# A change to a kernel

A Trainium2 kernel in Tile. Each change is traced through the code before it is run; then its result is given, and at the end why.

## The reference

~~~python
import math
import jax, jax.numpy as jnp
from jax import lax
import numpy as np
D_MODEL = 1024
BATCH = 1
SEQ = 4096
DEPTH = 1
MIX_WIDTH = D_MODEL
CONV_WIDTH = MIX_WIDTH // 2
ATTN_HEADS = 8
HEAD_DIM = (MIX_WIDTH - CONV_WIDTH) // ATTN_HEADS
ATTN_WIDTH = ATTN_HEADS * HEAD_DIM
CONV_K = 3
DILATED_CONFIGS = ((128, 1), (512, 4), (2048, 16))
Q_BLOCK = 128
NUM_BUCKETS = 32
MAX_DISTANCE = 1024
EPS = 1e-6
NEG = -1e30
kernel_name = "hybrid_shortconv_dilated_attn_block"
def rmsnorm(x, w):
    xf = x.astype(jnp.float32)
    y = xf * lax.rsqrt(jnp.mean(xf * xf, axis=-1, keepdims=True) + EPS)
    return (y * w.astype(jnp.float32)).astype(x.dtype)
def t5_bucket(rel):
    half_b = NUM_BUCKETS // 2
    max_exact = half_b // 2
    ret = jnp.where(rel > 0, half_b, 0)
    n = jnp.abs(rel)
    nf = jnp.maximum(n, 1).astype(jnp.float32)
    large = max_exact + (jnp.log(nf / max_exact) / math.log(MAX_DISTANCE / max_exact)
                         * (half_b - max_exact)).astype(jnp.int32)
    large = jnp.minimum(large, half_b - 1)
    return ret + jnp.where(n < max_exact, n, large)
def dilated_window_attention(q, k, v, rel_bias, window, dilation):
    b, s, nh, dh = q.shape
    half = window // (2 * dilation)
    length = s // dilation
    n_blk = -(-length // Q_BLOCK)
    padded = n_blk * Q_BLOCK
    kb_len = Q_BLOCK + 2 * half
    bd = b * dilation
    def to_residue(t):
        t = t.reshape(b, length, dilation, nh, dh)
        return t.transpose(0, 2, 3, 1, 4).reshape(bd, nh, length, dh)
    qr = jnp.pad(to_residue(q), ((0, 0), (0, 0), (0, padded - length), (0, 0)))
    qr = qr.reshape(bd, nh, n_blk, Q_BLOCK, dh)
    pad_kv = ((0, 0), (0, 0), (half, padded - length + half), (0, 0))
    kr = jnp.pad(to_residue(k), pad_kv)
    vr = jnp.pad(to_residue(v), pad_kv)
    key_idx = jnp.arange(n_blk)[:, None] * Q_BLOCK + jnp.arange(kb_len)[None, :]
    kblk = kr[:, :, key_idx]
    vblk = vr[:, :, key_idx]
    logits = jnp.einsum('bhnqd,bhnkd->bhnqk', qr, kblk,
                        preferred_element_type=jnp.float32) * (dh ** -0.5)
    rel = jnp.arange(kb_len)[None, :] - half - jnp.arange(Q_BLOCK)[:, None]
    band = jnp.abs(rel) <= half
    buckets = t5_bucket(jnp.clip(rel, -half, half) * dilation)
    bias = rel_bias[buckets].astype(jnp.float32).transpose(2, 0, 1)
    key_pos = key_idx - half
    key_ok = (key_pos >= 0) & (key_pos < length)
    mask = band[None, :, :] & key_ok[:, None, :]
    logits = jnp.where(mask[None, None], logits + bias[None, :, None], NEG)
    m = jnp.max(logits, axis=-1, keepdims=True)
    p = jnp.exp(logits - m)
    denom = jnp.sum(p, axis=-1, keepdims=True)
    o = jnp.einsum('bhnqk,bhnkd->bhnqd', p, vblk.astype(jnp.float32)) / denom
    lse = (m + jnp.log(denom))[..., 0]
    o = o.reshape(bd, nh, padded, dh)[:, :, :length]
    o = o.reshape(b, dilation, nh, length, dh).transpose(0, 3, 1, 2, 4).reshape(b, s, nh, dh)
    lse = lse.reshape(bd, nh, padded)[:, :, :length]
    lse = lse.reshape(b, dilation, nh, length).transpose(0, 3, 1, 2).reshape(b, s, nh)
    return o, lse
def short_gated_conv(u, gate_b, gate_c, conv_w, conv_b):
    pad = (CONV_K - 1) // 2
    z = lax.conv_general_dilated(gate_c * u, conv_w[:, None, :].astype(u.dtype),
                                 window_strides=(1,), padding=((pad, pad),),
                                 dimension_numbers=('NWC', 'WIO', 'NWC'),
                                 feature_group_count=CONV_WIDTH)
    return gate_b * (z + conv_b.astype(u.dtype))
def setup_inputs(seed: int = 0) -> dict:
    key = jax.random.key(seed)
    ks = jax.random.split(key, 9)
    proj_cols = 4 * CONV_WIDTH + 4 * ATTN_WIDTH
    x = jax.random.normal(ks[0], (BATCH, SEQ, D_MODEL), jnp.float32)
    norm_w = 1.0 + 0.05 * jax.random.normal(ks[1], (D_MODEL,), jnp.float32)
    w_in = jax.random.normal(ks[2], (D_MODEL, proj_cols), jnp.float32) * D_MODEL ** -0.5
    conv_w = jax.random.normal(ks[3], (CONV_K, CONV_WIDTH), jnp.float32) * CONV_K ** -0.5
    conv_b = 0.01 * jax.random.normal(ks[4], (CONV_WIDTH,), jnp.float32)
    q_norm_w = 1.0 + 0.05 * jax.random.normal(ks[5], (HEAD_DIM,), jnp.float32)
    k_norm_w = 1.0 + 0.05 * jax.random.normal(ks[6], (HEAD_DIM,), jnp.float32)
    rel_bias = 0.5 * jax.random.normal(ks[7], (NUM_BUCKETS, ATTN_HEADS), jnp.float32)
    w_out = jax.random.normal(ks[8], (MIX_WIDTH, D_MODEL), jnp.float32) * MIX_WIDTH ** -0.5
    return {"x": x, "norm_w": norm_w, "w_in": w_in, "conv_w": conv_w, "conv_b": conv_b,
            "q_norm_w": q_norm_w, "k_norm_w": k_norm_w, "rel_bias": rel_bias, "w_out": w_out}
def reference(x, norm_w, w_in, conv_w, conv_b, q_norm_w, k_norm_w, rel_bias, w_out):
    b, s, _ = x.shape
    for _layer in range(DEPTH):
        h = rmsnorm(x, norm_w)
        proj = jnp.einsum('bsd,de->bse', h, w_in)
        c, a = CONV_WIDTH, ATTN_WIDTH
        splits = [c, 2 * c, 3 * c, 4 * c, 4 * c + a, 4 * c + 2 * a, 4 * c + 3 * a]
        u, g_b, g_c, z_conv, q, k, v, z_attn = jnp.split(proj, splits, axis=-1)
        y_conv = short_gated_conv(u, g_b, g_c, conv_w, conv_b) * jax.nn.silu(z_conv)
        q = rmsnorm(q.reshape(b, s, ATTN_HEADS, HEAD_DIM), q_norm_w)
        k = rmsnorm(k.reshape(b, s, ATTN_HEADS, HEAD_DIM), k_norm_w)
        v = v.reshape(b, s, ATTN_HEADS, HEAD_DIM)
        outs, lses = [], []
        for window, dilation in DILATED_CONFIGS:
            o_i, lse_i = dilated_window_attention(q, k, v, rel_bias, window, dilation)
            outs.append(o_i)
            lses.append(lse_i)
        mix = jax.nn.softmax(jnp.stack(lses, axis=0), axis=0)
        o = jnp.einsum('gbsh,gbshd->bshd', mix, jnp.stack(outs, axis=0))
        y_attn = o.reshape(b, s, ATTN_WIDTH).astype(x.dtype) * jax.nn.silu(z_attn)
        y = jnp.concatenate([y_conv, y_attn], axis=-1)
        x = x + jnp.einsum('bse,ed->bsd', y, w_out)
    return x
_drawn_inputs = setup_inputs
def setup_inputs(seed=0):
    import zlib
    import numpy as np
    out = dict(_drawn_inputs(seed))
    spreads = {}
    factors = {'conv_b': 8.0, 'q_norm_w': 8.0, 'k_norm_w': 8.0, 'rel_bias': 3.227}
    for name, (base, spread) in spreads.items():
        noise = np.random.default_rng([zlib.crc32(name.encode()), seed]).standard_normal(out[name].shape)
        drawn = base * np.exp(spread * noise) if base else spread * noise
        out[name] = __import__('jax').numpy.asarray(drawn.astype(out[name].dtype))
    for name, factor in factors.items():
        out[name] = (out[name] * factor).astype(out[name].dtype)
    return out
~~~

## The kernel

This version passes the check below. Parts that the changes do not touch are left out, as marked.

~~~python
import math
from contextlib import ExitStack
import concourse.bass as bass
import concourse.tile as tile
from concourse import mybir
from concourse._compat import with_exitstack
import concourse._compat as _compat
def _warn_once_fixed(msg, *args, **kwargs):
    kwargs.pop("level", None)
_compat.warn_once_per_call_stack = _warn_once_fixed
_compat.log.warn_once_per_call_stack = _warn_once_fixed
F32 = mybir.dt.float32
F32R = mybir.dt.float32r
F16 = mybir.dt.float16
I32 = mybir.dt.int32
AF = mybir.ActivationFunctionType
OP = mybir.AluOpType
AX = mybir.AxisListType
PSUM = bass.MemoryType.PSUM
DRAM = bass.MemoryType.DRAM
S = 4096
D = 1024
WC = 4 * D
H = 8
DH = 64
KT = D // 128
NT = S // 128
DILS = (1, 4, 16)
HALF = 64
NBK = 32
EPS = 1e-6
RW = 2 * (DH + 2)
P_SCALE = 16384.0
V_SCALE = 1024.0
QK_SCALE = 1024.0
BIG = 3.0e38
VEC = 383
def dap(t, off, dims):
    return bass.AP(tensor=t.tensor, offset=t.offset + off, ap=[list(d) for d in dims])
@with_exitstack
def tile_hybrid_block(
# ... lines 42 to 47 left out
    conv_b: bass.AP,
    q_norm_w: bass.AP,
    k_norm_w: bass.AP,
    rel_bias: bass.AP,
    w_out: bass.AP,
    onehot: bass.AP,
    out: bass.AP,
):
# ... lines 56 to 59 left out
    dram = ctx.enter_context(tc.tile_pool(name="dram", bufs=1, space=DRAM))
    hT_d = [dram.tile([128, KT, 256], F32, name=f"hT{c}") for c in range(16)]
    qs_d = dram.tile([H, 128, S], F16, name="qs_d")
    ks_d = dram.tile([H, 128, S], F16, name="ks_d")
    v_d = dram.tile([S, H, 128], F16, name="v_d")
    sz_d = dram.tile([S, 512], F32, name="sz_d")
    y_d = dram.tile([4, 128, S], F32, name="y_d")
    o_d = [dram.tile([S, 4, RW], F32, name=f"o_d{g}") for g in range(3)]
    vec_d = dram.tile([H, 3, VEC], F32, name="vec_d")
    bv_d = dram.tile([H, 3, 128, VEC], F32, name="bv_d")
    consts = ctx.enter_context(tc.tile_pool(name="consts", bufs=1))
    wpool = ctx.enter_context(tc.tile_pool(name="wpool", bufs=1))
    stage = [None]
    def bank(n, shape, dt=F32):
        return ps.tile(shape, dt, name=f"bank{n % 8}")
    identf = consts.tile([128, 128], F32, name="identf")
    ident16 = consts.tile([128, 128], F16, name="ident16")
    alpha = consts.tile([128, 1], F32, name="alpha")
    cvec = consts.tile([128, DH], F32, name="cvec")
    cw = consts.tile([128, 4, 4], F32, name="cw")
    wh = [wpool.tile([128, 512], F32R, name=f"wh{i}") for i in range(16)]
    wl = [wpool.tile([128, 512], F32R, name=f"wl{i}") for i in range(16)]
    hbh = [wpool.tile([128, KT, 256], F32R, name=f"hbh{i}") for i in range(2)]
    hbl = [wpool.tile([128, KT, 256], F32R, name=f"hbl{i}") for i in range(2)]
    def split(hi, lo, src, hi_eng, lo_eng):
        if len(hi.shape) == 3 and len(src.shape) == 2:
            src = src.rearrange("p (a b) -> p a b", a=hi.shape[1])
        if hi_eng is nc.scalar:
            nc.scalar.activation(hi, src, AF.Copy)
        else:
            hi_eng.tensor_copy(hi, src)
        lo_eng.tensor_tensor(lo, src, hi.bitcast(F32), op=OP.subtract)
    def stage_in(src):
        st = stage[0].tile([128, 512], F32, name="wst")
        nc.sync.dma_start(st if len(src.ap) == 2 else st.rearrange("p (a b) -> p a b", a=src.ap[1][1]), src)
        return st
    def w_tasks(pieces, ahead=3):
        got = {}
        def dma(n):
            got[n] = stage_in(pieces[n][2])
        def spl(n):
            hi, lo, _, he, le = pieces[n]
            split(hi, lo, got.pop(n), he, le)
        tasks = [lambda n=n: dma(n) for n in range(ahead)]
        for n in range(len(pieces)):
            tasks.append(lambda n=n: spl(n))
            if n + ahead < len(pieces):
                tasks.append(lambda n=n: dma(n + ahead))
        return tasks
    def spaced(tasks, first, gap):
        out = tasks[:4] + [lambda: None] * first
        for n, task in enumerate(tasks[4:]):
            out.append(task)
            if n % 2 or n > 7:
                out += [lambda: None] * gap
        return out
    def run_tasks(tasks, n=None):
        for _ in range(len(tasks) if n is None else min(n, len(tasks))):
            tasks.pop(0)()
    def conv_w_pieces(sweep, g):
        pieces = []
        for kt in range(KT):
            src = dap(w_in, kt * 128 * WC + (2 * sweep + g) * 128, [[WC, 128], [512, 4], [1, 128]])
            pieces.append((wh[g * 8 + kt], wl[g * 8 + kt], src,
                           *((nc.scalar, nc.gpsimd if kt % 2 else nc.vector) if sweep == 0 else (nc.scalar if kt % 2 else nc.vector, nc.gpsimd))))
        return pieces
    def w_out_pieces(g):
        pieces = []
        for i in range(8 * g, 8 * g + 8):
            kt, j = i // 2, i % 2
            src = w_out[kt * 128:(kt + 1) * 128, j * 512:(j + 1) * 512]
            pieces.append((wh[i], wl[i], src, nc.scalar, nc.gpsimd if i % 2 else nc.vector))
        return pieces
    phA = ExitStack()
    stage[0] = phA.enter_context(tc.tile_pool(name="stageA", bufs=4))
    pa = phA.enter_context(tc.tile_pool(name="pa", bufs=1))
    ps = ctx.enter_context(tc.tile_pool(name="ps", bufs=1, space=PSUM))
    wh2 = [pa.tile([128, 512], F32R, name=f"wh2_{i}") for i in range(16)]
    wl2 = [pa.tile([128, 512], F32R, name=f"wl2_{i}") for i in range(16)]
    vinv = pa.tile([128, 512], F32, name="vinv")
    mhalf = pa.tile([128, H], F32, name="mhalf")
    nc.vector.memset(mhalf, -0.5)
    XT = {}
    def load_x(t):
        XT[t] = pa.tile([128, D], F32, name="xt", bufs=2)
        nc.sync.dma_start(XT[t], xf[t * 128:(t + 1) * 128, :])
    load_x(0)
    nwc = pa.tile([128, KT], F32, name="nwc")
    nc.sync.dma_start(nwc, dap(norm_w, 0, [[1, 128], [128, KT]]))
    cq = pa.tile([128, 3, DH], F32, name="cq")
    nc.sync.dma_start(cq[:, 0, :], dap(q_norm_w, 0, [[0, 128], [1, DH]]))
    nc.sync.dma_start(cq[:, 1, :], dap(k_norm_w, 0, [[0, 128], [1, DH]]))
    jp = pa.tile([128, 128], I32, name="wk", bufs=3)
    nc.gpsimd.iota(jp, pattern=[[1, 128]], base=0, channel_multiplier=-1)
    nc.vector.tensor_scalar(identf, jp, 0.0, None, op0=OP.is_equal)
    nc.vector.tensor_copy(ident16, identf)
    ones = pa.tile([128, 128], F32R, name="ones")
    nc.vector.tensor_scalar(ones, jp, 0.0, 1.0, op0=OP.mult, op1=OP.add)
    def w_in_piece(cg, kt):
        return w_in[kt * 128:(kt + 1) * 128, cg * 512:(cg + 1) * 512]
    def w_in_tasks(cg, hi, lo):
        return w_tasks([(hi[kt], lo[kt], w_in_piece(cg, kt), nc.scalar, nc.vector) for kt in range(KT)])
    def rsqrt1(ss, n, scale, tag):
        ms = pa.tile([128, n], F32, name="rs_m" + tag, bufs=4)
        r0 = pa.tile([128, n], F32, name="rs_r" + tag, bufs=4)
        nc.vector.tensor_scalar(ms, ss, scale, EPS, op0=OP.mult, op1=OP.add)
        nc.gpsimd.tensor_tensor(r0, ms, mhalf[:, :n], op=OP.pow)
        return ms, r0
    def rsqrt2(rs, mul):
        ms, r0 = rs
        tt = pa.tile(ms.shape, F32, name=f"rs_t{ms.shape[1]}", bufs=2)
        nc.vector.tensor_tensor(tt, r0, r0, op=OP.mult)
        nc.vector.tensor_tensor(tt, tt, ms, op=OP.mult)
        nc.vector.tensor_scalar(tt, tt, -0.5 * mul, 1.5 * mul, op0=OP.mult, op1=OP.add)
        nc.vector.tensor_tensor(r0, r0, tt, op=OP.mult)
        return r0
    HT = {}
    RX = {}
    def stats1(t):
        sq = pa.tile([128, D], F16, name="xsq")
        ss = pa.tile([128, 1], F32, name="ssx", bufs=2)
        nc.scalar.activation(sq, XT[t], AF.Square, accum_out=ss)
        RX[t] = rsqrt1(ss, 1, 1.0 / D, "x")
    def stats2(t):
        nc.vector.tensor_scalar(XT[t], XT[t], rsqrt2(RX.pop(t), 1.0), None, op0=OP.mult)
    def x_transpose(t):
        half = slice((t % 2) * 128, (t % 2) * 128 + 128)
        hi, lo = hbh[(t // 2) % 2][:, :, half], hbl[(t // 2) % 2][:, :, half]
        for g in range(2):
            p = bank(4 + g, [128, 4, 128])
            h32 = pa.tile([128, 4, 128], F32, name="h32", bufs=3)
            for k in range(4):
                kt = 4 * g + k
                nc.tensor.transpose(p[:, k, :], XT[t][:, kt * 128:(kt + 1) * 128], identf)
            s = slice(4 * g, 4 * g + 4)
            nc.vector.tensor_tensor(h32, p, nwc[:, s, None].to_broadcast([128, 4, 128]), op=OP.mult)
            nc.scalar.activation(hi[:, s], h32, AF.Copy)
            nc.gpsimd.tensor_tensor(lo[:, s], h32, hi[:, s].bitcast(F32), op=OP.subtract)
            nc.sync.dma_start(hT_d[t // 2][:, s, half], h32)
        HT[t] = (hi, lo)
    def mm(ts, j, hi_w, lo_w, between=None):
        out = [bank(j + n, [128, 512]) for n in range(len(ts))]
        for kt in range(KT):
            for p, t in zip(out, ts):
                hi, lo = HT[t]
                nc.tensor.matmul(p, hi[:, kt, :], hi_w[kt], start=kt == 0, stop=False)
                nc.tensor.matmul(p, hi[:, kt, :], lo_w[kt], start=False, stop=False)
                nc.tensor.matmul(p, lo[:, kt, :], hi_w[kt], start=False, stop=kt == KT - 1)
            for task in (between or {}).get(kt, ()):
                task()
        return out
    Q16 = {}
    PQ = {}
    def post_qk1(t, which, p):
        sq = pa.tile([128, 512], F32, name="wk", bufs=3)
        nc.scalar.activation(sq, p, AF.Square)
        ss = pa.tile([128, H], F32, name="ssq", bufs=2)
        nc.vector.tensor_reduce(ss, sq.rearrange("p (h d) -> p h d", h=H), axis=AX.X, op=OP.add)
        PQ[t, which] = (p, rsqrt1(ss, H, 1.0 / DH, "q"))
    def post_qk2(t, which, buf=None):
        p, rs = PQ.pop((t, which))
        r = rsqrt2(rs, 1.0 if which == "q" else QK_SCALE)
        qn = pa.tile([128, H, DH], F32, name="wk", bufs=3)
        nc.vector.tensor_tensor(qn, p.rearrange("p (h d) -> p h d", h=H),
                                r[:, :, None].to_broadcast([128, H, DH]), op=OP.mult)
        if which == "q":
            nc.vector.tensor_tensor(qn, qn, cvec[:, None, :].to_broadcast([128, H, DH]), op=OP.mult)
        q16 = pa.tile([128, H, 128], F16, name="h16" + (buf or which))
        nc.scalar.activation(q16[:, :, 0:DH], qn, AF.Copy)
        nc.vector.tensor_tensor(q16[:, :, DH:128], qn, q16[:, :, 0:DH], op=OP.subtract)
        Q16[t, which] = q16
    def stacks(t, which):
        p = bank(6 + (which == "k"), [128, H, 128], F16)
        q16 = Q16.pop((t, which))
        for h in range(H):
            nc.tensor.transpose(p[:, h, :], q16[:, h, :], ident16)
        e = pa.tile([128, H, 128], F16, name="ste", bufs=2)
        nc.scalar.activation(e, p, AF.Copy)
        dst = qs_d if which == "q" else ks_d
        nc.sync.dma_start(dap(dst, t * 128, [[S, 128], [128 * S, H], [1, 128]]), e)
    def post_v(t, p):
        v16 = pa.tile([128, H, 128], F16, name="h16v")
        v32 = pa.tile([128, 512], F32, name="wk", bufs=3)
        nc.vector.tensor_tensor(v32, p, vs, op=OP.mult)
        pv = v32.rearrange("p (h d) -> p h d", h=H)
        nc.scalar.activation(v16[:, :, 0:DH], pv, AF.Copy)
        nc.vector.tensor_tensor(v16[:, :, DH:128], pv, v16[:, :, 0:DH], op=OP.subtract)
        nc.sync.dma_start(v_d[t * 128:(t + 1) * 128], v16)
    def post_z(t, p):
        sz = pa.tile([128, 512], F32, name="wk", bufs=3)
        nc.scalar.activation(sz, p, AF.Tanh, scale=0.5)
        nc.vector.scalar_tensor_tensor(sz, sz, 1.0, p, op0=OP.add, op1=OP.mult)
        nc.gpsimd.tensor_tensor(sz, sz, vinv, op=OP.mult)
        nc.sync.dma_start(sz_d[t * 128:(t + 1) * 128], sz)
    vs = pa.tile([128, 512], F32, name="vs")
    def w_v_tasks():
        got = {}
        def dma(n):
            got[n] = stage_in(w_in_piece(6, n))
        def spl(n):
            st = got.pop(n)
            nc.scalar.activation(wl2[8 + n], st, AF.Abs, scale=nwc[:, n:n + 1])
            split(wh2[n], wl2[n], st, nc.scalar, nc.vector)
        def fin():
            pcs = bank(7, [128, 512])
            for n in range(KT):
                nc.tensor.matmul(pcs, ones, wl2[8 + n], start=n == 0, stop=n == KT - 1)
            nc.vector.tensor_scalar(vinv, pcs, 1e-30, None, op0=OP.max)
            nc.vector.reciprocal(vs, vinv)
            nc.vector.tensor_scalar(vs, vs, V_SCALE, None, op0=OP.mult)
            nc.vector.tensor_scalar(vinv, vinv, 0.5 / (V_SCALE * P_SCALE), None, op0=OP.mult)
        tasks = [lambda n=n: dma(n) for n in range(3)]
        for n in range(KT):
            tasks.append(lambda n=n: spl(n))
            if n + 3 < KT:
                tasks.append(lambda n=n: dma(n + 3))
        return tasks + [fin]
    rb = pa.tile([NBK + 1, H], F32, name="rb")
    ria = pa.tile([128, 1], F32, name="ria")
    OH = {}
    def bias_load(g):
        if g == 0:
            nc.vector.memset(rb, 1.0)
            nc.sync.dma_start(rb[0:NBK, :], rel_bias)
        OH[g] = pa.tile([128, 512], F32, name="wk", bufs=3)
        nc.sync.dma_start(OH[g][0:NBK + 1, 0:VEC], onehot[:, g, :])
    def bias_rows(g):
        if g == 0:
            nc.vector.reciprocal(ria, alpha)
        oh = OH.pop(g)
        bv = pa.tile([128, 512], F32, name="wk", bufs=3)
        p = bank(4, [128, 512])
        nc.tensor.matmul(p[0:H, 0:VEC], rb, oh[0:NBK + 1, 0:VEC], start=True, stop=True)
        nc.vector.tensor_scalar(bv[0:H, 0:VEC], p[0:H, 0:VEC], ria[0:H, :], BIG, op0=OP.mult, op1=OP.min)
        nc.sync.dma_start(vec_d[:, g, :], bv[0:H, 0:VEC])
    def bias_copies(g):
        nc.sync.dma_start(dap(bv_d, g * 128 * VEC, [[3 * 128 * VEC, H], [VEC, 128], [1, VEC]]),
                          dap(vec_d, g * VEC, [[3 * VEC, H], [0, 128], [1, VEC]]))
    def first_chunk_pieces():
        pieces = []
        for g in range(4):
            s = slice(2 * g, 2 * g + 2)
            pieces.append((hbh[0][:, s], hbl[0][:, s], hT_d[0][:, s], nc.scalar, nc.vector))
        return pieces
    def taps():
        for j in range(3):
            nc.sync.dma_start(cw[:, :, j], dap(conv_w, j * 512, [[1, 128], [128, 4]]))
        nc.sync.dma_start(cw[:, :, 3], dap(conv_b, 0, [[1, 128], [128, 4]]))
    def gains():
        nc.vector.scalar_tensor_tensor(cq[:, 2, :], cq[:, 0, :], -0.125, cq[:, 1, :], op0=OP.mult, op1=OP.mult)
        cab = pa.tile([128, DH], F32, name="cab")
        nc.vector.scalar_tensor_tensor(cab, cq[:, 2, :], -1.0, cq[:, 2, :], op0=OP.mult, op1=OP.max)
        cm = pa.tile([128, 2], F32, name="cm")
        nc.vector.tensor_reduce(cm[:, 0:1], cab, axis=AX.X, op=OP.max)
        nc.vector.tensor_scalar(cm[:, 0:1], cm[:, 0:1], 1e-30, None, op0=OP.max)
        nc.vector.tensor_scalar(alpha, cm[:, 0:1], 1.0 / (QK_SCALE * QK_SCALE), None, op0=OP.mult)
        nc.vector.reciprocal(cm[:, 1:2], cm[:, 0:1])
        nc.vector.tensor_scalar(cvec, cq[:, 2, :], cm[:, 1:2], QK_SCALE, op0=OP.mult, op1=OP.mult)
    WQ, WK, WV, WZ = (wh[0:8], wl[0:8]), (wh[8:16], wl[8:16]), (wh2[0:8], wl2[0:8]), (wh2[8:16], wl2[8:16])
    load_x(1)
    tq = w_in_tasks(4, *WQ)
    run_tasks(tq, 3)
    stats1(0)
    stats1(1)
    stats2(0)
    x_transpose(0)
    stats2(1)
    x_transpose(1)
    run_tasks(tq)
    pq = mm((0, 1), 0, *WQ)
    run_tasks(w_in_tasks(5, *WK))
    pk = mm((0, 1), 2, *WK)
    load_x(2)
    load_x(3)
    tv = w_v_tasks()
    run_tasks(tv, 5)
    post_qk1(0, "q", pq[0])
    post_qk1(1, "q", pq[1])
    gains()
    run_tasks(tv, 4)
    post_qk2(0, "q")
    run_tasks(tv, len(tv) - 1)
    pv = mm((0, 1), 4, *WV)
    post_qk2(1, "q", "v")
    run_tasks(tv)
    stacks(0, "q")
    tz = w_in_tasks(7, *WZ)
    run_tasks(tz, 5)
    post_qk1(0, "k", pk[0])
    post_qk1(1, "k", pk[1])
    stats1(2)
    run_tasks(tz, 4)
    post_qk2(0, "k")
    stats2(2)
    run_tasks(tz)
    stacks(1, "q")
    pz = mm((0, 1), 0, *WZ)
    post_qk2(1, "k", "q")
    post_v(0, pv[0])
    post_v(1, pv[1])
    stacks(0, "k")
    x_transpose(2)
    stacks(1, "k")
    stats1(3)
    stats2(3)
    pq = mm((2,), 2, *WQ)[0]
    post_z(0, pz[0])
    post_z(1, pz[1])
    for t in range(2, NT - 2):
        post_qk1(t, "q", pq)
        x_transpose(t + 1)
        load_x(t + 2)
        post_qk2(t, "q")
        pk = mm((t,), 1, *WK)[0]
        if 6 <= t < 9:
            bias_load(t - 6)
        post_qk1(t, "k", pk)
        stats1(t + 2)
        pv = mm((t,), 2, *WV)[0]
        stacks(t, "q")
        post_qk2(t, "k")
        stats2(t + 2)
        post_v(t, pv)
        pz = mm((t,), 3, *WZ)[0]
        post_z(t, pz)
        if t + 1 < NT - 2:
            pq = mm((t + 1,), 0, *WQ)[0]
        else:
            break
        stacks(t, "k")
        if 6 <= t < 9:
            bias_rows(t - 6)
# ... lines 392 to 395 left out
        if t == 13:
            nc.vector.tensor_scalar(cw, cw, 0.5, None, op0=OP.mult)
    a, b = NT - 2, NT - 1
    tw = w_tasks(first_chunk_pieces() + conv_w_pieces(0, 0) + conv_w_pieces(0, 1), 4)
    run_tasks(tw, 4)
    x_transpose(b)
    nxt = lambda: run_tasks(tw, 2)
    between = {n: [nxt] for n in range(8)}
    between[0] = [lambda: stacks(a - 1, "k")]
    pq = mm((a, b), 0, *WQ, between)
    between = {n: [nxt] for n in range(8)}
    between[0] = [lambda: post_qk1(a, "q", pq[0]), lambda: post_qk1(b, "q", pq[1])]
    between[2].append(lambda: post_qk2(a, "q"))
    between[4].append(lambda: post_qk2(b, "q", "v"))
    pk = mm((a, b), 2, *WK, between)
    between = {n: [nxt] for n in range(8)}
    between[0] = [lambda: post_qk1(a, "k", pk[0]), lambda: post_qk1(b, "k", pk[1]), lambda: stacks(a, "q")]
    between[2].append(lambda: stacks(b, "q"))
    between[2].append(lambda: post_qk2(a, "k"))
    between[4].append(lambda: post_qk2(b, "k", "q"))
    pv = mm((a, b), 4, *WV, between)
    run_tasks(tw)
    between = {0: [lambda: post_v(a, pv[0])], 2: [lambda: stacks(a, "k")], 3: [lambda: post_v(b, pv[1])],
               4: [lambda: stacks(b, "k")]}
    pz = mm((a, b), 0, *WZ, between)
    post_z(a, pz[0])
    post_z(b, pz[1])
    phA.close()
    phB = ExitStack()
    stage[0] = phB.enter_context(tc.tile_pool(name="stageB", bufs=4))
    pb = phB.enter_context(tc.tile_pool(name="pb", bufs=1))
    CO, XR, Y, YC, YA, PR = {}, {}, {}, {}, {}, {}
    def y_src(t):
        return dap(y_d, t * 128, [[S, 128], [128 * S, 4], [1, 128]])
    def y_piece(t):
        at = (slice(None), slice(4 * (t // 2), 4 * (t // 2) + 4), slice((t % 2) * 128, (t % 2) * 128 + 128))
        YC[t] = (hbh[0][at], hbl[0][at])
        return (*YC[t], y_src(t), nc.scalar, nc.gpsimd)
    def conv_half(t, j):
        hi, lo = YC[t]
        PR[t, j] = p = bank((2 * t + j) % 6, [128, 512])
        for kt in range(4):
            w_h, w_l = wh[2 * kt + j], wl[2 * kt + j]
            nc.tensor.matmul(p, hi[:, kt, :], w_h, start=kt == 0, stop=False)
            nc.tensor.matmul(p, hi[:, kt, :], w_l, start=False, stop=False)
            yield
            nc.tensor.matmul(p, lo[:, kt, :], w_h, start=False, stop=False)
            yield
    def y_transpose(t):
        ya = Y.pop(t)
        YA[t] = p = bank(6 + t % 2, [128, 4, 128])
        for j in range(4):
            nc.tensor.transpose(p[:, j, :], ya[:, 2 * j:2 * j + 2, :], identf)
    def join(t, ot, sz, tiles):
        nm, dn = ot[:, :, :, DH], ot[:, :, :, DH + 1]
        mn, w, dd, den, *a = tiles
        mn, den = mn[:, 0], den[:, 0]
        nc.vector.tensor_tensor(mn, nm[:, 0], nm[:, 1], op=OP.min)
        nc.vector.tensor_tensor(mn, mn, nm[:, 2], op=OP.min)
        nc.vector.tensor_tensor(w, mn[:, None, :].to_broadcast([128, 3, H]), nm, op=OP.subtract)
        nc.scalar.activation(w, w, AF.Exp)
        nc.vector.tensor_tensor(dd, w, dn, op=OP.mult)
        nc.vector.tensor_tensor(den, dd[:, 0], dd[:, 1], op=OP.add)
        nc.vector.tensor_tensor(den, den, dd[:, 2], op=OP.add)
        nc.vector.reciprocal(mn, den)
        nc.vector.tensor_tensor(w, w, mn[:, None, :].to_broadcast([128, 3, H]), op=OP.mult)
        for g in range(3):
            eng = nc.gpsimd if g == 2 else nc.vector
            eng.tensor_tensor(a[g], ot[:, g, :, 0:DH], w[:, g, :, None].to_broadcast([128, H, DH]), op=OP.mult)
        nc.vector.tensor_tensor(a[0], a[0], a[1], op=OP.add)
        nc.vector.tensor_tensor(a[0], a[0], a[2], op=OP.add)
# ... lines 467 to 469 left out
    def c_first():
# ... lines 471 to 476 left out
        sm = pb.tile([128, 256], F32, name="cu")
        tiles, at = [], 0
        for n in (1, 3, 3, 1):
            tiles.append(sm[:, at:at + n * H].rearrange("p (n h) -> p n h", n=n))
            at += n * H
        for g in range(3):
            ja = stage[0].tile([128, 512], F32, name="wst") if g == 2 else pb.tile([128, 2, 256], F32, name="hb32", bufs=2)
            ja = ja if g == 2 else ja.rearrange("p a b -> p (a b)")
            tiles.append(ja.rearrange("p (h e) -> p h e", h=H))
        first["args"] = (0, ot, m2[:, 0:512], tiles)
    HP = {}
    def load_h(n, g):
        if n < 32:
            h32 = pb.tile([128, 2, 256], F32, name="hb32", bufs=2)
            nc.sync.dma_start(h32, hT_d[n % 16][:, 2 * g:2 * g + 2])
            HP[n, g] = h32
    def split_h(n, g):
        if n < 32:
            s = slice(2 * g, 2 * g + 2)
            split(hbh[n % 2][:, s], hbl[n % 2][:, s], HP.pop((n, g)), nc.vector, nc.gpsimd)
    MB, GB = {}, {}
    bg = []
    todo = []
    def conv_tail(c, cg, m, gt):
        w = 257 if c == 15 else 256
        cc = ctile("cc", 257, 2)
        k = cw[:, cg, :]
        a = 1 if c == 0 else 0
        t0 = c * 256 - 1
        def f0():
            nc.vector.tensor_scalar(cc[:, :w], m[:, 0:w], k[:, 0:1], k[:, 3:4], op0=OP.mult, op1=OP.add)
        def f1():
            nc.vector.scalar_tensor_tensor(cc[:, :w], m[:, 1:1 + w], k[:, 1:2], cc[:, :w], op0=OP.mult, op1=OP.add)
        def f2():
            nc.vector.scalar_tensor_tensor(cc[:, :w], m[:, 2:2 + w], k[:, 2:3], cc[:, :w], op0=OP.mult, op1=OP.add)
            nc.gpsimd.tensor_tensor(cc[:, :w], cc[:, :w], gt[:, :w], op=OP.mult)
        def f3():
            nc.sync.dma_start(y_d[cg, :, t0 + a:t0 + w], cc[:, a:w])
        return [f0, f1, f2] + [lambda: None] * 10 + [f3]
    load_h(1, 0)
    load_h(1, 1)
    early = {}
    for name, w, bufs in (("mb0", 259, 2), ("gb0", 257, 2), ("cu", 256, 1), ("ct", 256, 1), ("cc", 257, 2)):
        early[name] = pb.tile([128, w], F32, name=name, bufs=bufs)
    def ctile(name, w, bufs=1):
        return early.pop(name) if name in early else pb.tile([128, w], F32, name=name, bufs=bufs)
    def conv_gen():
        ne = 0
        for n in range(32):
            sweep, c = divmod(n, 16)
            hi, lo = hbh[n % 2], hbl[n % 2]
            for g in range(2):
                cg = 2 * sweep + g
                m = ctile(f"mb{g}", 259, 2)
                gt = ctile(f"gb{g}", 257, 2)
                if c == 0:
                    if g == 1:
                        run_tasks(bg)
                    nc.vector.memset(m[:, 0:2], 0.0)
                    nc.vector.memset(gt[:, 0:1], 0.0)
# ... lines 537 to 541 left out
                MB[g], GB[g] = m, gt
                cu = ct = None
                for e, j in enumerate((0, 2, 3, 1)):
                    p = bank((2, 0, 1)[ne % 3], [128, 256])
                    ne += 1
                    for kt in range(KT):
                        wj = slice(j * 128, j * 128 + 128)
                        w_h, w_l = wh[g * 8 + kt][:, wj], wl[g * 8 + kt][:, wj]
                        nc.tensor.matmul(p, w_h, hi[:, kt, :], start=kt == 0, stop=False)
                        nc.tensor.matmul(p, w_h, lo[:, kt, :], start=False, stop=False)
                        nc.tensor.matmul(p, w_l, hi[:, kt, :], start=False, stop=kt == KT - 1)
                        if kt < KT - 1:
                            yield
                    if j == 0:
# ... lines 556 to 559 left out
                    elif j == 3:
                        ct = ctile("ct", 256)
                        nc.scalar.activation(ct, p, AF.Tanh, scale=0.5)
                        nc.vector.scalar_tensor_tensor(ct, ct, 1.0, p, op0=OP.add, op1=OP.mult)
                    else:
                        nc.vector.tensor_tensor(gt[:, 1:257], p, ct, op=OP.mult)
                        todo.extend(conv_tail(c, cg, m, gt))
                    if g == 0:
                        split_h(n + 1, e)
                        load_h(n + 1 + (e + 2) // 4, (e + 2) % 4)
                    yield
                if c == 15:
                    run_tasks(bg)
                    pieces = conv_w_pieces(1, g) if sweep == 0 else w_out_pieces(g)
                    bg.extend(spaced(w_tasks(pieces, 4), 6, 1))
                if n == 30 and g == 1:
                    bg.extend(spaced(w_tasks([y_piece(t) for t in range(4)], 4), 6, 1))
        c_first()
        for t, j in ((0, 0), (0, 1), (1, 0)):
            yield from conv_half(t, j)
    dense = conv_gen()
    state = dict(done=False, owed=0.0)
    def fill(n):
        state["owed"] += n
        while state["owed"] >= 1.0 and not state["done"]:
            state["owed"] -= 1.0
            if bg:
                bg.pop(0)()
            if todo:
                todo.pop(0)()
            try:
                next(dense)
            except StopIteration:
                state["done"] = True
    qs = [pb.tile([128, S], F16, name=f"qs{i}") for i in range(2)]
    ks = [pb.tile([128, S], F16, name=f"ks{i}") for i in range(2)]
    kx = [pb.tile([128, S], F16, name=f"kx{i}") for i in range(2)]
    bt = pb.tile([128, 4, 2, 256], F32, name="bt")
    def b_slot(pr, g):
        return 3 if pr == 3 and g == 1 else g
    def load_bias(pr, g):
        for i in range(2):
            nc.sync.dma_start(bt[:, b_slot(pr, g), i, :], dap(bv_d, ((2 * pr + i) * 3 + g) * 128 * VEC + 127, [[VEC - 1, 128], [1, 256]]))
    def load_stacks(pr, a, b):
        c = slice(a, b)
        for i in range(2):
            h = 2 * pr + i
            nc.sync.dma_start(qs[i][:, c], qs_d[h, :, c])
            nc.sync.dma_start(ks[i][:, c], ks_d[h, :, c])
            nc.sync.dma_start(kx[i][0:64, c], ks_d[h, 64:128, c])
            nc.sync.dma_start(kx[i][64:128, c], ks_d[h, 0:64, c])
    VR = H * 128
    def v_rows(pr, tok, dims):
        return dap(v_d, tok * VR + pr * 256, dims)
    def load_v(pr, g, grp):
        d = DILS[g]
        vt = pb.tile([128, 12, 256], F16, name="vt", bufs=2)
# ... lines 617 to 654 left out
    VT, OT, ST = {}, {}, {}
    def cols(d, r, a, n):
        return slice(r + d * a, r + d * (a + n - 1) + 1, d)
    def qk(u):
        U = units[u]
        if U["b"] == 0:
            OT[U["gi"]] = pb.tile([128, 8, 2, DH + 2], F32, name="ot", bufs=2)
        p = bank(3 if u % 2 else 6, [128, 2, 256])
        qc, kc = cols(U["d"], U["r"], U["q0"], 128), cols(U["d"], U["r"], U["k0"], U["kn"])
        for i in range(2):
            nc.tensor.matmul(p[:, i, 0:U["kn"]], qs[i][:, qc], ks[i][:, kc], start=True, stop=False)
            nc.tensor.matmul(p[:, i, 0:U["kn"]], qs[i][:, qc], kx[i][:, kc], start=False, stop=True)
        ST[u] = p
    def logits(u):
        U = units[u]
        ot, kn, p = OT[U["gi"]], U["kn"], ST[u]
        L = pb.tile([128, 2, 256], F32, name="L", bufs=3)
        for i in range(2):
            nc.vector.tensor_tensor_reduce(
                out=L[:, i, 0:kn], in0=p[:, i, 0:kn], in1=bt[:, b_slot(U["pr"], U["g"]), i, U["b0"]:U["b0"] + kn],
                scale=alpha, scalar=BIG, op0=OP.add, op1=OP.min, accum_out=ot[:, U["b"], i, DH:DH + 1])
        ST[u] = L
    def exps(u):
        U = units[u]
        ot, kn, b, L = OT[U["gi"]], U["kn"], U["b"], ST[u]
        for i in range(2):
            nc.scalar.activation(L[:, i, 0:kn], L[:, i, 0:kn], AF.Exp, scale=-1.0,
                                 bias=ot[:, b, i, DH:DH + 1], accum_out=ot[:, b, i, DH + 1:DH + 2])
    def tr(u):
        L = ST[u]
        p = bank(4 if u % 2 else 7, [128, 2, 2, 128])
        for j, c0 in enumerate(units[u]["cut"]):
            for i in range(2):
                nc.tensor.transpose(p[:, j, i, :], L[:, i, c0:c0 + 128], identf)
        ST[u] = p
    def p_hi(u):
        hi = pb.tile([128, 2, 2, 128], F16, name="ph", bufs=2)
        nc.scalar.activation(hi, ST[u], AF.Copy, scale=P_SCALE)
        ST[u] = (ST[u], hi)
    def p_lo(u):
        p, hi = ST[u]
        lo = pb.tile([128, 2, 2, 128], F16, name="pl", bufs=2)
        nc.vector.scalar_tensor_tensor(lo, p, P_SCALE, hi, op0=OP.mult, op1=OP.subtract)
        ST[u] = (hi, lo)
    def av(u):
        U = units[u]
        hi, lo = ST.pop(u)
# ... lines 702 to 714 left out
    def o_sum(u):
        U = units[u]
        ot = OT[U["gi"]]
        o = ot[:, U["b"], :, 0:DH]
        nc.vector.tensor_tensor(o, o, ST.pop(u)[:, :, 0:DH], op=OP.add)
    def o_store(gi):
        U = units[8 * gi]
# ... lines 722 to 736 left out
    NU = len(units)
# ... lines 738 to 744 left out
    for u in range(NU):
        U = units[u]
# ... lines 747 to 801 left out
    pc = ctx.enter_context(tc.tile_pool(name="pc", bufs=1))
    def c_load(t):
        r = slice(t * 128, (t + 1) * 128)
        ot = pc.tile([128, 3, H, DH + 2], F32, name="co", bufs=3)
        for g in range(3):
            nc.sync.dma_start(ot[:, g].rearrange("p h e -> p (h e)"), o_d[g][r].rearrange("p a e -> p (a e)"))
        sz = pc.tile([128, 512], F32, name="csz", bufs=3)
        nc.sync.dma_start(sz, sz_d[r])
        CO[t] = (ot, sz)
    def xr_load(t):
        XR[t] = pc.tile([128, D], F32, name="cxr", bufs=4)
        nc.sync.dma_start(XR[t], xf[t * 128:(t + 1) * 128])
    def y_load(t):
        Y[t] = pc.tile([128, 4, 128], F32, name="cyc", bufs=3)
        nc.sync.dma_start(Y[t], y_src(t))
    def conv_part(t):
        hi = pc.tile([128, 4, 128], F32R, name="ych", bufs=3)
        lo = pc.tile([128, 4, 128], F32R, name="ycl", bufs=3)
        split(hi, lo, Y.pop(t), nc.scalar, nc.gpsimd)
        YC[t] = (hi, lo)
    def join_tiles():
        return ([pc.tile([128, n, H], F32, name=f"jn{i}", bufs=2) for i, n in enumerate((1, 3, 3, 1))]
                + [pc.tile([128, H, DH], F32, name=f"ja{g}", bufs=2) for g in range(3)])
    def y_split(t):
        p = YA.pop(t)
        hi = pc.tile([128, 4, 128], F32R, name="yah", bufs=2)
        lo = pc.tile([128, 4, 128], F32R, name="yal", bufs=2)
        split(hi, lo, p, nc.scalar, nc.vector)
        YA[t] = (hi, lo)
    def attn_half(t):
        res = pc.tile([128, D], F32, name="res", bufs=2)
        hi, lo = YA.pop(t)
# ... lines 834 to 887 left out
_INS = ['x', 'norm_w', 'w_in', 'conv_w', 'conv_b', 'q_norm_w', 'k_norm_w', 'rel_bias', 'w_out']
_OUTS = [((1, 4096, 1024), 'float32')]
def kernel(**inputs):
# ... lines 891 to 898 left out
    for name, a in named:
        arrays[f"in_{name}_dram"] = a
        args.append(nc.dram_tensor(f"in_{name}_dram", a.shape, _mybir.dt.from_np(a.dtype), kind="ExternalInput").ap())
    for i, (shape, dtype) in enumerate(_OUTS):
        dt = _mybir.dt.from_np(_np.dtype(dtype))
        args.append(nc.dram_tensor(f"out_{i}_dram", shape, dt, kind="ExternalOutput").ap())
# ... lines 905 to 907 left out
    got = tuple(r.results[0][f"out_{i}_dram"] for i in range(len(_OUTS)))
    return got[0]
~~~

## The check

Each version is built for the chip and then run in the instruction-level simulator with its race detector on. The run must end, and the outputs must be finite and agree with the reference within bounds. A version can fail by a data race, a semaphore race, a deadlock, NaN or inf, wrong values, a read of memory that it has not written, or a refusal by the build. The simulator fills memory that was never written with NaN and refuses most reads of bytes that still belong to an earlier tile. Tile gives a tile its slot at its first write; tiles of one tag take their slots in the order in which the code first writes them, while other ready work may be reordered; a deadlock over slots is found when the kernel is built.

## Change 1, to the kernel above

~~~diff
--- before.py
+++ after.py
@@ -146,9 +146,7 @@
     load_x(0)
     nwc = pa.tile([128, KT], F32, name="nwc")
     nc.sync.dma_start(nwc, dap(norm_w, 0, [[1, 128], [128, KT]]))
-    cq = pa.tile([128, 3, DH], F32, name="cq")
-    nc.sync.dma_start(cq[:, 0, :], dap(q_norm_w, 0, [[0, 128], [1, DH]]))
-    nc.sync.dma_start(cq[:, 1, :], dap(k_norm_w, 0, [[0, 128], [1, DH]]))
+    load_x(1)
     jp = pa.tile([128, 128], I32, name="wk", bufs=3)
     nc.gpsimd.iota(jp, pattern=[[1, 128]], base=0, channel_multiplier=-1)
     nc.vector.tensor_scalar(identf, jp, 0.0, None, op0=OP.is_equal)
@@ -157,8 +155,6 @@
     nc.vector.tensor_scalar(ones, jp, 0.0, 1.0, op0=OP.mult, op1=OP.add)
     def w_in_piece(cg, kt):
         return w_in[kt * 128:(kt + 1) * 128, cg * 512:(cg + 1) * 512]
-    def w_in_tasks(cg, hi, lo):
-        return w_tasks([(hi[kt], lo[kt], w_in_piece(cg, kt), nc.scalar, nc.vector) for kt in range(KT)])
     def rsqrt1(ss, n, scale, tag):
         ms = pa.tile([128, n], F32, name="rs_m" + tag, bufs=4)
         r0 = pa.tile([128, n], F32, name="rs_r" + tag, bufs=4)
@@ -182,7 +178,7 @@
         RX[t] = rsqrt1(ss, 1, 1.0 / D, "x")
     def stats2(t):
         nc.vector.tensor_scalar(XT[t], XT[t], rsqrt2(RX.pop(t), 1.0), None, op0=OP.mult)
-    def x_transpose(t):
+    def x_transpose(t, eng=nc.gpsimd):
         half = slice((t % 2) * 128, (t % 2) * 128 + 128)
         hi, lo = hbh[(t // 2) % 2][:, :, half], hbl[(t // 2) % 2][:, :, half]
         for g in range(2):
@@ -194,19 +190,21 @@
             s = slice(4 * g, 4 * g + 4)
             nc.vector.tensor_tensor(h32, p, nwc[:, s, None].to_broadcast([128, 4, 128]), op=OP.mult)
             nc.scalar.activation(hi[:, s], h32, AF.Copy)
-            nc.gpsimd.tensor_tensor(lo[:, s], h32, hi[:, s].bitcast(F32), op=OP.subtract)
+            eng.tensor_tensor(lo[:, s], h32, hi[:, s].bitcast(F32), op=OP.subtract)
             nc.sync.dma_start(hT_d[t // 2][:, s, half], h32)
         HT[t] = (hi, lo)
-    def mm(ts, j, hi_w, lo_w, between=None):
+    def mm(ts, j, hi_w, lo_w, between=None, run=1):
         out = [bank(j + n, [128, 512]) for n in range(len(ts))]
-        for kt in range(KT):
-            for p, t in zip(out, ts):
+        for k0 in range(0, KT, run):
+            for n, (p, t) in enumerate(zip(out, ts)):
                 hi, lo = HT[t]
-                nc.tensor.matmul(p, hi[:, kt, :], hi_w[kt], start=kt == 0, stop=False)
-                nc.tensor.matmul(p, hi[:, kt, :], lo_w[kt], start=False, stop=False)
-                nc.tensor.matmul(p, lo[:, kt, :], hi_w[kt], start=False, stop=kt == KT - 1)
-            for task in (between or {}).get(kt, ()):
-                task()
+                for kt in range(k0, k0 + run):
+                    nc.tensor.matmul(p, hi[:, kt, :], hi_w[kt], start=kt == 0, stop=False)
+                    nc.tensor.matmul(p, hi[:, kt, :], lo_w[kt], start=False, stop=False)
+                    nc.tensor.matmul(p, lo[:, kt, :], hi_w[kt], start=False, stop=kt == KT - 1)
+                    if n == len(ts) - 1:
+                        for task in (between or {}).get(kt, ()):
+                            task()
         return out
     Q16 = {}
     PQ = {}
@@ -252,28 +250,32 @@
         nc.gpsimd.tensor_tensor(sz, sz, vinv, op=OP.mult)
         nc.sync.dma_start(sz_d[t * 128:(t + 1) * 128], sz)
     vs = pa.tile([128, 512], F32, name="vs")
-    def w_v_tasks():
+    def w_steps():
+        W = ((4, wh[0:8], wl[0:8]), (5, wh[8:16], wl[8:16]), (6, wh2[0:8], wl2[0:8]), (7, wh2[8:16], wl2[8:16]))
+        pieces = [(cg, kt, hi[kt], lo[kt]) for cg, hi, lo in W for kt in range(KT)]
         got = {}
         def dma(n):
-            got[n] = stage_in(w_in_piece(6, n))
-        def spl(n):
+            if n < len(pieces):
+                got[n] = stage_in(w_in_piece(*pieces[n][:2]))
+        def step(n):
+            cg, kt, hi, lo = pieces[n]
             st = got.pop(n)
-            nc.scalar.activation(wl2[8 + n], st, AF.Abs, scale=nwc[:, n:n + 1])
-            split(wh2[n], wl2[n], st, nc.scalar, nc.vector)
-        def fin():
-            pcs = bank(7, [128, 512])
-            for n in range(KT):
-                nc.tensor.matmul(pcs, ones, wl2[8 + n], start=n == 0, stop=n == KT - 1)
-            nc.vector.tensor_scalar(vinv, pcs, 1e-30, None, op0=OP.max)
-            nc.vector.reciprocal(vs, vinv)
-            nc.vector.tensor_scalar(vs, vs, V_SCALE, None, op0=OP.mult)
-            nc.vector.tensor_scalar(vinv, vinv, 0.5 / (V_SCALE * P_SCALE), None, op0=OP.mult)
-        tasks = [lambda n=n: dma(n) for n in range(3)]
+            if cg == 6:
+                nc.scalar.activation(wl2[8 + kt], st, AF.Abs, scale=nwc[:, kt:kt + 1])
+            split(hi, lo, st, nc.scalar, nc.gpsimd if n % 3 == 2 and n > 8 else nc.vector)
+            dma(n + 4)
+        for n in range(4):
+            dma(n)
+        return [lambda n=n: step(n) for n in range(len(pieces))]
+    def v_sums():
+        pcs = bank(7, [128, 512])
         for n in range(KT):
-            tasks.append(lambda n=n: spl(n))
-            if n + 3 < KT:
-                tasks.append(lambda n=n: dma(n + 3))
-        return tasks + [fin]
+            nc.tensor.matmul(pcs, ones, wl2[8 + n], start=n == 0, stop=n == KT - 1)
+        nc.vector.tensor_scalar(vinv, pcs, 1e-30, None, op0=OP.max)
+    def v_scales():
+        nc.vector.reciprocal(vs, vinv)
+        nc.vector.tensor_scalar(vs, vs, V_SCALE, None, op0=OP.mult)
+        nc.vector.tensor_scalar(vinv, vinv, 0.5 / (V_SCALE * P_SCALE), None, op0=OP.mult)
     rb = pa.tile([NBK + 1, H], F32, name="rb")
     ria = pa.tile([128, 1], F32, name="ria")
     OH = {}
@@ -316,53 +318,49 @@
         nc.vector.reciprocal(cm[:, 1:2], cm[:, 0:1])
         nc.vector.tensor_scalar(cvec, cq[:, 2, :], cm[:, 1:2], QK_SCALE, op0=OP.mult, op1=OP.mult)
     WQ, WK, WV, WZ = (wh[0:8], wl[0:8]), (wh[8:16], wl[8:16]), (wh2[0:8], wl2[0:8]), (wh2[8:16], wl2[8:16])
-    load_x(1)
-    tq = w_in_tasks(4, *WQ)
-    run_tasks(tq, 3)
+    tw = w_steps()
+    cq = pa.tile([128, 3, DH], F32, name="cq")
+    nc.sync.dma_start(cq[:, 0, :], dap(q_norm_w, 0, [[0, 128], [1, DH]]))
+    nc.sync.dma_start(cq[:, 1, :], dap(k_norm_w, 0, [[0, 128], [1, DH]]))
+    step = lambda: run_tasks(tw, 1)
     stats1(0)
     stats1(1)
     stats2(0)
-    x_transpose(0)
+    x_transpose(0, nc.vector)
+    run_tasks(tw, 2)
     stats2(1)
-    x_transpose(1)
-    run_tasks(tq)
-    pq = mm((0, 1), 0, *WQ)
-    run_tasks(w_in_tasks(5, *WK))
-    pk = mm((0, 1), 2, *WK)
+    run_tasks(tw, 2)
+    x_transpose(1, nc.vector)
+    run_tasks(tw, 4)
+    pq = mm((0, 1), 0, *WQ, {kt: [step] for kt in range(KT)}, 4)
+    between = {kt: [step] for kt in range(KT)}
+    between[0].append(lambda: post_qk1(0, "q", pq[0]))
+    between[1].append(lambda: post_qk1(1, "q", pq[1]))
+    between[2].append(gains)
+    between[3].append(lambda: post_qk2(0, "q"))
+    between[5].append(lambda: post_qk2(1, "q", "v"))
+    pk = mm((0, 1), 2, *WK, between)
     load_x(2)
     load_x(3)
-    tv = w_v_tasks()
-    run_tasks(tv, 5)
-    post_qk1(0, "q", pq[0])
-    post_qk1(1, "q", pq[1])
-    gains()
-    run_tasks(tv, 4)
-    post_qk2(0, "q")
-    run_tasks(tv, len(tv) - 1)
-    pv = mm((0, 1), 4, *WV)
-    post_qk2(1, "q", "v")
-    run_tasks(tv)
-    stacks(0, "q")
-    tz = w_in_tasks(7, *WZ)
-    run_tasks(tz, 5)
-    post_qk1(0, "k", pk[0])
-    post_qk1(1, "k", pk[1])
-    stats1(2)
-    run_tasks(tz, 4)
-    post_qk2(0, "k")
-    stats2(2)
-    run_tasks(tz)
-    stacks(1, "q")
-    pz = mm((0, 1), 0, *WZ)
-    post_qk2(1, "k", "q")
-    post_v(0, pv[0])
-    post_v(1, pv[1])
-    stacks(0, "k")
-    x_transpose(2)
-    stacks(1, "k")
-    stats1(3)
-    stats2(3)
-    pq = mm((2,), 2, *WQ)[0]
+    between = {kt: [step] for kt in range(KT)}
+    between[0] += [lambda: post_qk1(0, "k", pk[0]), lambda: stacks(0, "q")]
+    between[1].append(lambda: post_qk1(1, "k", pk[1]))
+    between[2].append(lambda: stacks(1, "q"))
+    between[3].append(lambda: post_qk2(0, "k"))
+    between[5].append(lambda: post_qk2(1, "k", "q"))
+    v_sums()
+    pv = mm((0, 1), 0, *WV, between)
+    between = {kt: [step] for kt in range(KT)}
+    between[0].append(lambda: stacks(0, "k"))
+    between[1].append(lambda: stats1(2))
+    between[2].append(lambda: stats2(2))
+    between[3] += [lambda: x_transpose(2), v_scales]
+    between[4] += [lambda: stacks(1, "k"), lambda: stats1(3)]
+    between[5].append(lambda: post_v(0, pv[0]))
+    between[6].append(lambda: stats2(3))
+    between[7].append(lambda: post_v(1, pv[1]))
+    pz = mm((0, 1), 2, *WZ, between)
+    pq = mm((2,), 0, *WQ)[0]
     post_z(0, pz[0])
     post_z(1, pz[1])
     for t in range(2, NT - 2):
~~~

### Trace

1. The hunks in the diff's order.
- `cq` and its two DMAs move below `w_steps()`; `load_x(1)` (tag `xt`, bufs=2) moves up. `w_in_tasks` goes.
- `x_transpose` gains `eng` for the `lo` subtraction into `hbl`.
- `mm` gains `run`, which blocks the kt loop per bank.
- `w_v_tasks` becomes `w_steps` (32 pieces, tag `wst`, bufs=4), `v_sums` (bank 7) and `v_scales` (`vs`, `vinv`).
- The prologue is reordered: pq banks 0,1; pk 2,3; pv 0,1 (was 4,5); pz 2,3 (was 0,1); pq of tile 2 bank 0 (was 2). The helpers run from `between`.

2. Names. Does anything printed still call `w_in_tasks`, `w_v_tasks`, `tq`, `tv` or `tz`? Every printed use is replaced. The partly omitted lines 392 to 395 and others cannot be checked for this. The default `eng=nc.gpsimd` is evaluated at the def, after `nc.vector.memset(mhalf, -0.5)` already used `nc`. `step` looks up `tw` when called; `tw` is rebound only after the main loop, where `nxt` is used instead.

3. `mm` with run=4, ts=(0,1). k0=0: n=0 issues kt 0..3 on bank 0, then n=1 issues kt 0..3 on bank 1, with one task after each kt. k0=4 does the same for 4..7. `start=kt == 0` is true once per bank, and the closing `stop=kt == KT - 1` comes at kt=7. The Trainium skill's PSUM page says a first matmul clears bits over its own 2 KiB bank, so bank 1's start leaves bank 0's partial sum alone. With run=1 the order is the old one: kt on every bank, then tasks. All eight keys are visited once in both forms.

4. Weight steps against their readers. `run_tasks(tw, 2)`, `2` and `4` give steps 0..7, which are all WQ pieces, before `pq = mm(...)`. The pq call runs 8..15 (WK) before pk is traced. The pk call runs 16..23 (WV) before pv. The pv call runs 24..31 (WZ) before pz. In the pz call `step` meets an empty list, and `min(n, len(tasks))` makes it a no-op. No matmul reads a weight that is unwritten at its place in the code.

5. Are the absolute values in `wl2[8:16]` overwritten before they are summed? Steps 16..23 write `wl2[8 + kt]` for kt 0..7 through `AF.Abs`. `v_sums()` stands after the pk call and before the pv call, and reads all eight. Step 24, the first to write `wl2[8]` as WZ's low half, is traced inside pv after its kt=0 matmuls. Tile therefore sees a write after a read and orders it. Had `v_sums` come after pv, the sums would have used residuals; its position excludes that.

6. Staging slots. DMAs 0..3 fill four `wst` slots. Step 0 reads slot 0 twice, then `dma(4)` asks for that slot. Step 16 reads its tile with Abs, Copy and subtract, all before `dma(20)`. Step 27 calls `dma(31)`, and from step 28 the `if n < len(pieces)` test stops further loads. Each new first write waits only on readers traced earlier, so no slot cycle forms.

7. Engine choice. `n % 3 == 2 and n > 8` picks GpSimd for 11, 14, 17 and so on. Its operands are `wl`, `wst` and `wh`, all SBUF; GpSimd's ban on PSUM is not touched. `x_transpose(0, nc.vector)` subtracts `hi` from `h32`, both SBUF with 128 partitions from 0, so the different-quadrant hazard does not arise.

8. PSUM banks 0 and 1. Old tiles pq[0] and pq[1] are last read by `post_qk2(0, "q")` at kt=3 and `post_qk2(1, "q", "v")` at kt=5 of pk. pv's first matmuls come later. pv[0] is last read by `post_v(0, ...)` at kt=5 of pz, pv[1] at kt=7. Then `mm((2,), 0, *WQ)` takes bank 0, and bank 1 waits for the loop's pk.

9. Banks 2 and 3. pk[0] ends with `post_qk2(0, "k")` at kt=3 of pv, pk[1] with `post_qk2(1, "k", "q")` at kt=5. pz follows. `post_z(0)` and `post_z(1)` precede the loop's pv on bank 2 and pz on bank 3. The loop's pq for t=3 reuses bank 0 after `post_qk2(2, "q")`.

10. Banks 4 to 7. Transposes of tile 2 use 4 and 5 while pz is open on 2 and 3. `stacks` for q uses 6 during pv. `pcs` on bank 7 is read by `nc.vector.tensor_scalar(vinv, pcs, ...)` before `stacks(0, "k")` first writes the bank in pz. No open accumulation shares a bank with a transpose.

11. Could an `h16` tag deadlock? h16q: `post_qk2(0,"q")`, read by `stacks(0,"q")` at pv kt=0, rewritten at pv kt=5, read by `stacks(1,"k")` at pz kt=4, rewritten in the loop. h16v: written at pk kt=5, read by `stacks(1,"q")` at pv kt=2, rewritten by `post_v(0)` at pz kt=5. h16k: written at pv kt=3, read at pz kt=0. Every reader precedes the next writer.

12. Other tags. `wk` has three slots and each `sq`, `qn`, `v32` is consumed inside its helper; `jp` is consumed before `ones` is done. `rs_mq`/`rs_rq` hold at most two pairs of four. `xt`: load 2 follows `x_transpose(0)`, load 3 follows `x_transpose(1)`, load 4 in the loop follows `x_transpose(2)`.

13. Scalars and gains. `cq` is loaded before `gains`, which runs at kt=2 of pk; `cvec` is first read at kt=3. `v_scales` at pz kt=3 reads `vinv` from `v_sums`; `vs` is first read at kt=5, and scaled `vinv` in `post_z` after pz. Running `v_scales` later would have left `vs` unwritten; its key 3 precedes key 5.

14. Tile 2 chain in pz: stats1 at kt=1, stats2 at kt=2, transpose at kt=3 into `hbh[1]`, while pz reads `hbh[0]`. Tile 3: stats1 at kt=4, stats2 at kt=6, transpose in the loop. `HT[2]` exists before `mm((2,), ...)`.

15. Weighing. SBUF tiles are unchanged in size, and the arithmetic is the same apart from which engine subtracts. The riskiest new access is WZ's write of `wl2[8 + kt]` over the absolute values; it is closed by `v_sums()` standing between the pk and pv calls. No fault was found in the printed lines, so the forecast is that the version will pass.

Verdict before the run: it passes the check (chance of passing: 93 in 100).

### Result

The version passed the check.

## Why change 1 passed

A near version produced NaN or inf:

~~~text
NonfiniteError: h16v_772 has 65392 nonfinite elements, 99.7802734375%
~~~

From that version to this one:

~~~diff
--- before.py
+++ after.py
@@ -349,6 +349,6 @@
     between[3].append(lambda: post_qk2(0, "k"))
     between[5].append(lambda: post_qk2(1, "k", "q"))
+    v_sums()
     pv = mm((0, 1), 0, *WV, between)
-    v_sums()
     between = {kt: [step] for kt in range(KT)}
     between[0].append(lambda: stacks(0, "k"))
~~~

The place most easily broken is `wl2[8:16]`, which serves twice. While `pk` is traced, pieces 16..23 store there the absolute values written by `AF.Abs`. While `pv` is traced, `step` runs pieces 24..31 and overwrites the same tiles with WZ's low halves. `v_sums()` stands before `pv = mm((0, 1), 0, *WV, between)`, so its eight matmuls read the absolute values, and the later writes must wait for them.

The near version had `v_sums()` after that call. The sums then ran over signed subtraction residuals, so they came out tiny or negative. `vinv` became tiny, or 1e-30 through `OP.max`; its reciprocal times `V_SCALE` made `vs` huge, and `v32` exceeded what F16 holds. The message names `h16v_772` with 65392 nonfinite elements at 99.7802734375%, which is 65392 of 65536, the size of one half, 128 x 8 x 64. That is likely the `AF.Copy` into `v16[:, :, 0:DH]`.

The deciding rule is Tile's: it orders accesses by the order in which they are written, so an overwritten value is a legal, ordered read of the wrong data. No race is reported.

On a chip. No chip run of this version is shown, and a pass in the simulator leaves that open.

The trace in hindsight. Step 5 decided it: it found the double use of `wl2[8:16]`, the overwrite from piece 24 on, and said that `v_sums` after `pv` would sum residuals. The near run bears this out; the trace did not go on to the F16 overflow. The recount agrees: 2+2+4 pieces before `pq`, then 8 each in `pq`, `pk` and `pv`, 32 in all, none left for `pz`. Step 2 left open whether unprinted lines still call a removed name; the pass settles that none does. The bank and tag orders of steps 8 to 12 stand in the printed code.

To carry over. When loads are interleaved into matmul loops and a tile holds temporary data before its final contents, check that the reader of the temporary data is written before the first task that overwrites it, since Tile will order a misplaced read without complaint.
